# A change to a kernel

A Trainium2 kernel in raw Bass. Each change is traced through the code before it is run; then its result is given, and at the end why.

## The inputs

From the reference program:

~~~python
D_MODEL = 1024
BATCH = 1
SEQ = 512
DEPTH = 2
CHUNK = 64
EPS = 1e-6
GLA_HEADS = 4
GLA_DK = 64
GLA_DV = 128
GLA_GATE_RANK = 16
GLA_GATE_TAU = 16.0
GLA_QK = GLA_HEADS * GLA_DK
GLA_V = GLA_HEADS * GLA_DV
GDN_HEADS = 4
GDN_DK = 128
GDN_DV = 128
GDN_CONV = 4
GDN_QK = GDN_HEADS * GDN_DK
GDN_V = GDN_HEADS * GDN_DV
GDN_QKV = 2 * GDN_QK + GDN_V
AB_SPLITS = [GLA_QK, GLA_QK, GLA_V, GLA_GATE_RANK, GLA_V, GDN_QKV, GDN_HEADS, GDN_HEADS, GDN_V]
AB_IN = sum(AB_SPLITS)
AB_MIX = GLA_V + GDN_V
SWA_Q_HEADS = 16
SWA_KV_HEADS = 4
SWA_GROUP = SWA_Q_HEADS // SWA_KV_HEADS
SWA_HEAD_DIM = 64
WINDOW = 128
WIN_CHUNKS = WINDOW // CHUNK
ROPE_THETA = 10000.0
SWA_SPLITS = [SWA_Q_HEADS * SWA_HEAD_DIM, SWA_KV_HEADS * SWA_HEAD_DIM, SWA_KV_HEADS * SWA_HEAD_DIM]
SWA_IN = sum(SWA_SPLITS)
SWA_OUT = SWA_Q_HEADS * SWA_HEAD_DIM
N_EXPERTS = 16
N_GROUPS = 4
EXPERTS_PER_GROUP = N_EXPERTS // N_GROUPS
TOPK_GROUPS = 1
TOP_K = 2
D_EXPERT = 512
N_EVEN = (DEPTH + 1) // 2
~~~

The reference program's inputs, by name, type and shape:

~~~text
x: float32 [1, 512, 1024]
c: float32 [1, 1024]
positions: int32 [1, 512]
router_w: float32 [1024, 16]
router_bias: float32 [16]
ada_w: float32 [2, 1024, 6144]
ada_b: float32 [2, 6144]
norm_mix: float32 [2, 1024]
norm_ffn: float32 [2, 1024]
ab_w_in: float32 [1, 1024, 3608]
gla_gate_w2: float32 [1, 16, 256]
gla_gate_b: float32 [1, 256]
gla_norm: float32 [1, 128]
gdn_conv: float32 [1, 4, 1536]
gdn_a_log: float32 [1, 4]
gdn_dt_bias: float32 [1, 4]
gdn_norm: float32 [1, 128]
ab_w_out: float32 [1, 1024, 1024]
swa_w_in: float32 [1, 1024, 1536]
swa_q_norm: float32 [1, 64]
swa_k_norm: float32 [1, 64]
swa_sinks: float32 [1, 16]
swa_w_out: float32 [1, 1024, 1024]
moe_w_gate: float32 [2, 16, 1024, 512]
moe_w_up: float32 [2, 16, 1024, 512]
moe_w_down: float32 [2, 16, 512, 1024]
~~~

## The kernel

This version passes the check below. Parts that the changes do not touch are left out, as marked.

~~~python
from contextlib import ExitStack
import concourse.bass as bass
import numpy as np
from concourse import mybir
P = 128
SEQ, D = 512, 1024
TT = SEQ // P
KD = D // P
CHUNK = 64
EPS = 1e-6
HEADS = 4
GLA_DK, DV = 64, 128
RANK = 16
QW, NQ, NKV, HD = 1024, 16, 4, 64
NE, NGRP, FF = 16, 4, 512
RING = 4
# ... lines 17 to 23 stand in the diff
NPAR = 1088
F32 = mybir.dt.float32
I32 = mybir.dt.int32
U32 = mybir.dt.uint32
F32R = mybir.dt.float32r
ALU = mybir.AluOpType
ACT = mybir.ActivationFunctionType
AX = mybir.AxisListType
C_GA = 2 * HEADS * GLA_DK + HEADS * DV
C_ZA = C_GA + RANK
C_QKVB = C_ZA + HEADS * DV
C_AB = C_QKVB + 3 * HEADS * DV
C_ZB = C_AB + 2 * HEADS
DESC_TOP = 1000.0
ROUND = 1.5 * 2.0 ** 23
TURN = (6.28125, 0.0019340515136718750, float(2 * np.pi - 6.28125 - 0.0019340515136718750))
PI_BELOW = 3.1415925
CONST_WIDTHS = [
    ("tri", P), ("later", P), ("strict_bias", P), ("incl_bias", P), ("lev", 6 * P), ("in_chunk", 2 * P),
    ("ident", P), ("ones", P), ("before", P), ("iota", P), ("swa_bias", 2 * 192),
    ("inv_freq", 32), ("desc16", 16), ("desc48", 48), ("which", 16), ("entry", 8),
]
CONST_AT, _n = {}, 0
for _name, _w in CONST_WIDTHS:
    CONST_AT[_name] = (_n, _w)
    _n += _w
NCONST = _n
NEARLY = CONST_AT["ident"][0]
def constants():
    j, i = np.arange(P)[:, None], np.arange(P)[None, :]
    same = (j // CHUNK) == (i // CHUNK)
    c = {
        "ident": j == i, "tri": same & (j <= i), "later": same & (j > i),
        "strict_bias": np.where(same & (j < i), 0.0, NEG), "incl_bias": np.where(same & (j <= i), 0.0, NEG),
        "ones": np.ones((P, P)), "before": j < i, "iota": np.broadcast_to(i, (P, P)),
        "inv_freq": np.broadcast_to((10000.0 ** (-np.arange(32) / 32))[None, :], (P, 32)),
        "desc16": np.broadcast_to(16.0 - np.arange(16)[None, :], (P, 16)),
        "desc48": np.broadcast_to(DESC_TOP - np.arange(48)[None, :], (P, 48)),
        "which": np.broadcast_to(np.arange(16)[None, :], (P, 16)),
        "entry": np.concatenate([2.0 * (P * np.arange(TT)[None, :] + j) + n + 1 for n in range(2)], axis=1),
    }
    lev = []
    for n in range(6):
        s = 1 << n
        lev.append(((i // (2 * s)) == (j // (2 * s))) & ((i // s) % 2 == 1) & ((j // s) % 2 == 0))
    c["lev"] = np.concatenate(lev, axis=1)
    c["in_chunk"] = np.concatenate([np.broadcast_to(j // CHUNK == n, (P, P)) for n in range(2)], axis=1)
    q, k = np.arange(P)[:, None], np.arange(192)[None, :]
    seen = (k // CHUNK == q // CHUNK) | (k // CHUNK == q // CHUNK + 1)
    c["swa_bias"] = np.concatenate([np.where(seen & (k >= CHUNK), 0.0, NEG), np.where(seen, 0.0, NEG)], axis=1)
    out = np.zeros((P, NCONST), np.float32)
    for name, (a, w) in CONST_AT.items():
        out[:, a:a + w] = c[name].astype(np.float32)
    return out
class Steps:
    def __init__(self, sem, names, credit=0):
        self.sem, self.names, self.n, self.credit, self.k = sem, list(names), len(names), credit, 0
    def at(self, t, name):
        return (t + self.credit) * self.n + self.names.index(name) + 1
    def one(self, name):
        assert self.names[self.k % self.n] == name, (self.names[self.k % self.n], name)
        self.k += 1
        return 1
def build_block(nc, a, out):
    ctx = ExitStack()
    with ctx:
        def sem(name):
            return ctx.enter_context(nc.semaphore(name))
        def sb(name, shape, dt=F32):
            return ctx.enter_context(nc.sbuf_tensor(name, shape, dt))
        AREAS = [("ring", [P, RING, KD, 512]), ("x", [P, TT, D]), ("hT", [P, KD, SEQ]), ("early_mod", [P, NEARLY + 6 * D]),
                 ("const", [P, NCONST - NEARLY]), ("par", [P, NPAR]), ("work", [P, NWORK])]
        start = (nc.sbuf_base + 63) // 64 * 64
        sb("slab", [P, sum(int(np.prod(shape[1:])) for _, shape in AREAS) + 16])
        area, area_r = {}, {}
        for name, shape in AREAS:
            area[name] = nc.alloc_sbuf_tensor_at(name, shape, F32, offset=start)
            area_r[name] = nc.alloc_sbuf_tensor_at(name + "_r", shape, F32R, offset=start)
            start += 4 * int(np.prod(shape[1:]))
        ring, x, hT, early_mod, const, par, work = (area[name] for name, _ in AREAS)
        mod = early_mod[:, NEARLY:NEARLY + 6 * D]
        ovl_i = sb("ovl_i", [P, 32], I32)
        row_i, dest_i = (sb(n_, [P, 64], I32) for n_ in ("row_i", "dest_i"))
        row_over, dest_over = (sb(n_, [P, 1], I32) for n_ in ("row_over", "dest_over"))
        h_rows = [nc.dram_tensor(f"h_rows{l}", (SEQ, D), F32).ap() for l in range(2)]
        y_rows = [nc.dram_tensor(f"y_rows{l}", (2 * SEQ, D), F32).ap() for l in range(2)]
        pos_i = sb("pos_i", [P, TT], I32)
        ps = ctx.enter_context(nc.psum_tensor("ps", [P, 8, 512], F32))
        def cst(name, lo=0, n=None):
            o, w = CONST_AT[name]
            n = w if n is None else n
            if o < NEARLY:
                return early_mod[:, o + lo:o + lo + n]
            return const[:, o - NEARLY + lo:o - NEARLY + lo + n]
        top = {"par": 0, "work": 0}
        def carve(which, *shape, rounded=False):
            n = int(np.prod(shape))
            t = (area_r if rounded else area)[which]
            o = top[which]
            top[which] = o + n
            assert top[which] <= (NPAR if which == "par" else NWORK), (which, top[which])
            v = t[:, o:o + n]
            if len(shape) == 2:
                v = v.rearrange("p (a b) -> p a b", a=shape[0])
            elif len(shape) == 3:
                v = v.rearrange("p (a b c) -> p a b c", a=shape[0], b=shape[1])
            elif len(shape) == 4:
                v = v.rearrange("p (a b c d) -> p a b c d", a=shape[0], b=shape[1], c=shape[2])
            return v
        def bank(b, *shape):
            v = ps[:, b, :]
            if len(shape) == 2:
                v = v[:, 0:shape[0] * shape[1]].rearrange("p (a b) -> p a b", a=shape[0])
            elif len(shape) == 3:
                v = v[:, 0:shape[0] * shape[1] * shape[2]].rearrange("p (a b c) -> p a b c", a=shape[0], b=shape[1])
            return v
        ident = cst("ident")
# ... lines 141 to 170 left out
        out_written = sem("out_written")
# ... lines 172 to 211 left out
        MAT_PE = Steps(sem("gdn_mat_pe"), [f"{n}{t}" for t in tiles for n in ("rows", "kk")] + [f"x0{t}" for t in tiles])
# ... lines 213 to 218 left out
        GDP_PE = Steps(sem("gdn_prep_pe"), ["rows", "kq", "kv", "uw"])
        GDP_ACT = Steps(sem("gdn_prep_act"), ["exp", "eq", "wT"])
        GDP_DVE = Steps(sem("gdn_prep_dve"), ["rep", "d", "qk", "qd", "ku", "kb", "vb", "u"])
        GDN_DVE = Steps(sem("gdn_dve"), ["vn0", "s0", "vn1", "s1", "zg", "var", "n1", "n2", "n3", "rstd", "on"])
        GDN_ACT = Steps(sem("gdn_act"), ["ss", "ln", "rs"])
        GDO_ACT = Steps(sem("gdn_out_act"), ["oT"])
        GDN_PE = Steps(sem("gdn_pe"), ["ws0", "o0", "up0", "ws1", "o1", "up1"])
        GDO_PE = Steps(sem("gdn_out_pe"), ["oT"])
        outp_pe = Steps(sem("outp_pe"), ["job"])
        outp_dve = Steps(sem("outp_dve"), ["tmp", "x"])
        ROPE_DVE = Steps(sem("rope_dve"), ["pos", "ang", "k1", "k2", "r1", "r2", "r3", "r", "c1", "c2", "c3", "c"])
        ROPE_ACT = Steps(sem("rope_act"), ["sin", "cos"])
        QK_ACT = Steps(sem("qk_act"), ["sq", "ln", "exp"])
        QT_ACT = Steps(sem("qt_act"), ["q"])
        QK_DVE = Steps(sem("qk_dve"), ["ss", "var", "n1", "n2", "n3", "rstd", "a", "b", "c", "rope"])
        QT_DVE = Steps(sem("kt_dve"), ["k"])
        QK_POOL = Steps(sem("qk_pool"), ["c"])
        QK_PE = Steps(sem("qk_pe"), ["q", "k"])
        SCO_PE = Steps(sem("scores_pe"), [f"s{n}" for n in range(8)])
        SCO_DVE = Steps(sem("scores_dve"), [f"s{n}" for n in range(8)] + ["max", "m", "nm", "es"])
        SCO_ACT = Steps(sem("scores_act"), ["es", "exp"])
        VAL_PE = Steps(sem("values_pe"), ["t0"] + [x_ for n in range(1, 8) for x_ in (f"t{n}", f"v{n - 1}")] + ["v7", "oT"])
        VAL_DVE = Steps(sem("values_dve"), ["den", "rec", "o"])
        VAL_ACT = Steps(sem("values_act"), [f"t{n}" for n in range(8)] + ["oT"])
        RT_DVE = Steps(sem("router_dve"), ["e1", "sc", "sel", "pairs", "top", "low", "second", "gs", "gmax", "geq", "gw",
                                           "gmw", "gmask", "goff", "selm", "max1", "eq1", "w1", "mw1", "mk1", "selm2",
                                           "max2", "eq2", "w2", "mw2", "mk2", "mk", "l1", "l2", "l3", "place", "prod",
                                           "red", "wsum", "wrec", "wgt", "spread", "far", "dest", "rows", "fl", "key", "top8",
                                           "nov", "ent", "enti", "ei", "ovl"])
        RT_PE = Steps(sem("router_pe"), ["logits", "turned", "pos", "tab"])
        RT_ACT = Steps(sem("router_act"), ["exp"])
        chunks = [(0, 0), (0, 1)]
        for e_ in range(1, NE):
            chunks += [(e_, 0), (e_, 1), (e_ - 1, 2)]
        chunks.append((NE - 1, 2))
        chunk_of = {ew: m for m, ew in enumerate(chunks)}
        PART = "gud"
        def both(name):
            return [name + "a", name + "b"]
        def expert_names():
            pe_, act_, dve_ = ["t0"], both("hg0") + both("hu0") + ["xh0"], both("lg0") + both("lu0") + ["xl0"]
            for e in range(NE):
                pe_ += both(f"g{e}") + ([f"ht{e - 1}"] if e else []) + both(f"u{e}") + ([f"t{e + 1}"] if e + 1 < NE else [])
                pe_ += both(f"d{e - 1}") if e else []
                act_ += (both(f"hu{e}") if e else []) + ([f"y{e - 2}"] if e >= 2 else []) + [f"sg{e}"]
                act_ += [f"hh{e - 1}"] + both(f"hd{e - 1}") if e else []
                act_ += [f"hg{e + 1}a", f"xh{e + 1}", f"hg{e + 1}b"] if e + 1 < NE else []
                dve_ += both(f"lu{e}") + [f"hl{e - 1}"] + both(f"ld{e - 1}") if e else []
                dve_ += ([f"lg{e + 1}a"] if e + 1 < NE else []) + [f"he{e}"]
                dve_ += [f"xl{e + 1}", f"lg{e + 1}b"] if e + 1 < NE else []
            e = NE - 1
            pe_ += [f"ht{e}"] + both(f"d{e}")
            act_ += both(f"hd{e}") + [f"y{e - 1}", f"hh{e}", f"y{e}"]
# ... lines 272 to 282 left out
        CMB_DVE = Steps(sem("combine_dve"), [f"{n}{t}" for t in range(TT) for n in ("y", "x")])
# ... lines 284 to 287 left out
        yt_in = [sem(f"yt_in{t}") for t in range(TT)]
# ... lines 289 to 291 left out
        moe_done = sem("moe_done")
        experts_through = sem("experts_through")
        n_chunks = {"ada": 12, "ab": 8, "abo": 2, "moe": 0, "swa": 3, "swo": 2}
        order = [("ada", 0), ("ab", 0), ("abo", 0), ("moe", 0), ("ada", 1), ("swa", 1), ("swo", 1), ("moe", 1)]
# ... lines 296 to 307 left out
        def rows(w, n):
            return w.rearrange("(k p) f -> p k f", p=P)[:, :, n]
        h = carve("work", TT, D)
        cond_high, cond_low = (area_r["work"][:, o:o + D].rearrange("p (k m) -> p k m", k=KD) for o in (0, 3 * D))
        gain1, gain2 = h[:, 1], h[:, 2]
        junk_wide = work[:, NWORK - D:NWORK]
# ... lines 314 to 317 left out
        gaT = carve("work", SEQ)
# ... lines 319 to 341 left out
        spare = ring[:, 2:4].rearrange("p s k f -> p (s k f)")
        at, lev_at, xx, pm = (spare[:, 2048 * n:2048 * n + 2048].rearrange("p (t a b) -> p t a b", t=TT, a=HEADS) for n in range(4))
        prep = spare[:, 0:6144].rearrange("p (n s a b) -> p n s a b", n=6, s=2, a=HEADS)
        u_b, wt_b, qd_b, qkt = (prep[:, n] for n in range(4))
        ku_b = spare[:, 4096:6144].rearrange("p (s c a b) -> p s c a b", s=2, c=2, a=HEADS)
# ... lines 347 to 349 left out
        qkvT = carve("work", 12, 3 + SEQ)
# ... lines 351 to 371 left out
        kTz = carve("work", NKV, 2, CHUNK + SEQ)
# ... lines 373 to 384 left out
        xg = [work[:, D * n:D * n + D] for n in range(2)]
        yb = [work[:, D * n:D * n + D] for n in (2, 3)]
        top["work"] = TT * D
        hx_tmp = work[:, TT * D:TT * D + D]
# ... lines 389 to 401 left out
        logitsT = work[0:NE, xT_at:xT_at + SEQ]
        one_of = work[:, sg_at:sg_at + 8 * P].rearrange("p (j s) -> p j s", j=8)
        col_of = work[:, xT_at + SEQ:xT_at + 2 * SEQ].rearrange("p (j s) -> p j s", j=8)
# ... lines 405 to 419 left out
        red = carve("work", 3, 2, TT)
        fl = carve("work", 3, NE)
        key = carve("work", 3, NE)
        top8 = carve("work", 8)
        ent = carve("work", 8)
        nov = carve("work", 1)
        r_far = carve("work", 64)
# ... lines 427 to 434 left out
        yt = [hT.rearrange("p k f -> p (k f)")[:, 2 * D * n:2 * D * n + 2 * D] for n in range(2)]
        yt += [work[:, far_slot + 2 * D * n:far_slot + 2 * D * n + 2 * D] for n in range(2)]
# ... lines 437 to 449 left out
        def quarter(i):
            c, w, at_ = split_chunks[i // 4]
            k = slice(2 * (i % 4), 2 * (i % 4) + 2)
            high = area_r["work"][:, at_ + D * (i % 3):at_ + D * (i % 3) + D].rearrange("p (k f) -> p k f", k=2)
# ... lines 454 to 487 left out
        def rotations(multiply, t, which):
            for n in which:
# ... lines 490 to 496 left out
        def _(sp):
            def load(c, dst, src):
                if c >= RING:
                    sp.wait_ge(chunk_used, c - RING + 1)
                sp.dma_start(dst, src).then_inc(chunk_in[c % RING], 16)
            def load_columns(key, w, starts):
                for n, lo in enumerate(starts):
                    c = first[key] + n
                    load(c, slot(c), rows(w, slice(lo, lo + 512)))
            sp.dma_start(cond, a["c_cols"]).then_inc(cond_in, 16)
            load_columns(("ada", 0), a["ada_w"][0], range(0, 6 * D, 512))
            for n, lo in enumerate(AB_COLS):
                c = first[("ab", 0)] + n
                if n == 1:
                    if c >= RING:
                        sp.wait_ge(chunk_used, c - RING + 1)
                    sp.dma_start(slot(c)[:, :, 0:RANK], rows(a["ab_w_in"][0], slice(C_GA, C_GA + RANK))
                                 ).then_inc(small_in, 16)
                    load(c, slot(c)[:, :, RANK:RANK + 8], rows(a["ab_w_in"][0], slice(C_AB, C_AB + 8)))
                else:
                    load(c, slot(c), rows(a["ab_w_in"][0], slice(lo, lo + 512)))
            load_columns(("abo", 0), a["ab_w_out"][0], range(0, D, 512))
            def experts(l):
                c0 = first[("moe", l)]
                ws_ = [a["moe_w_gate"][l], a["moe_w_up"][l], a["moe_w_down"][l]]
                for m, (e, w) in enumerate(chunks):
                    s = m % MSLOTS
                    if m < RING:
                        sp.wait_ge(chunk_used, c0 + m - RING + 1)
                        if l == 0 and m == 0:
                            sp.wait_ge(phase_done, 9)
                    elif m == RING:
                        sp.wait_ge(RT_PE.sem, RT_PE.at(l, "logits"))
                    elif m == RING + 1:
                        sp.wait_ge(phase_done, 3 * (4 if l == 0 else 8))
                    else:
                        sp.wait_ge(ME_PE[l].sem, ME_PE[l].at(0, half_name(m - MSLOTS, 1)))
                    sp.dma_start(moe_slot[l][s], expert_src(ws_[w][e])).then_inc(moe_in[s], 16)
                sp.wait_ge(RT_DVE.sem, RT_DVE.at(l, "ovl"))
                n_over = sp.value_load(ovl_i[0:1, 8:9], min_val=0, max_val=MAXOVER)
                with sp.Fori(0, MAXOVER) as j:
                    e = sp.value_load(ovl_i[0:1, bass.ds(j, 1)], min_val=0, max_val=NE - 1)
                    with sp.If(n_over > j):
                        sp.wait_ge(OV_PE[l].sem, OV_PE[l].at(j - 1, "db"))
                        for w in range(3):
# ... lines 542 to 548 stand in the diff
            load_columns(("ada", 1), a["ada_w"][1], range(0, 6 * D, 512))
# ... lines 550 to 556 stand in the diff
        @block.gpsimd
        def _(pool):
            def param(dst, src):
                nc.gpsimd.dma_start(dst, src).then_inc(params_in, 16)
            def bc(v):
                return v.partition_broadcast(P)
            def pool_tt(out, in0, in1):
                return nc.gpsimd.tensor_tensor(out, in0, in1, ALU.mult)
            def gather(l, buf, rows_, landed):
                nc.gpsimd.indirect_dma_start(xg[buf], None, h_rows[l], bass.IndirectOffsetOnAxis(rows_, 0),
                                             bounds_check=SEQ - 1, oob_is_err=False).then_inc(landed, 16)
            def scatter(l, buf, rows_, landed):
                nc.gpsimd.indirect_dma_start(y_rows[l], bass.IndirectOffsetOnAxis(rows_, 0), yb[buf], None,
                                             bounds_check=2 * SEQ - 1, oob_is_err=False).then_inc(landed, 16)
            def scaled(buf):
                return nc.gpsimd.tensor_tensor(yb[buf], yb[buf], mod[:, 5 * D:6 * D], ALU.mult)
            def put_rows(l):
                for t in range(TT):
                    pool.wait_ge(TN_DVE.sem, TN_DVE.at(TT * l + t, "h"))
                    nc.gpsimd.dma_start(h_rows[l][P * t:P * t + P, :], h[:, t]).then_inc(h_out, 16)
            def experts(l):
                S, G = ME_PE[l], ME_POOL[l]
                put_rows(l)
                pool.wait_ge(h_out, 16 * TT * (l + 1))
                pool.wait_ge(RT_DVE.sem, RT_DVE.at(l, "rows"))
                for e in range(2):
                    gather(l, e, row_i[:, e:e + 1], xg_in[e])
                def put(e):
                    pool.wait_ge(ME_ACT[l].sem, ME_ACT[l].at(0, f"y{e}"))
                    scaled(e % 2).then_inc(G.sem, G.one(f"m{e}"))
                    pool.wait_ge(G.sem, G.at(0, f"m{e}"))
                    scatter(l, e % 2, dest_i[:, e:e + 1], y_out[e % 2])
                for e in range(2, NE):
                    pool.wait_ge(S.sem, S.at(0, f"t{e - 2}"))
                    gather(l, e % 2, row_i[:, e:e + 1], xg_in[e % 2])
                    if e >= 4:
                        put(e - 4)
                for e in range(NE - 4, NE):
                    put(e)
# ... lines 596 to 613 left out
                pool.sem_inc(moe_done, 1)
            def norm_shift(s):
                for t in (1, 3):
                    pool.wait_ge(norm_dve.sem, norm_dve.at(s, f"hx{t}"))
                    nc.gpsimd.tensor_tensor(h[:, t], h[:, t], mod[:, 0:D], ALU.add).then_inc(norm_pool.sem, norm_pool.one(f"h{t}"))
# ... lines 619 to 651 left out
        def _(pe):
# ... lines 653 to 661 left out
            def ada(l):
                pe.wait_ge(rep_dve.sem, rep_dve.at(l, "rep"))
                for n in range(12):
# ... lines 665 to 667 left out
                    for q in range(4):
# ... lines 669 to 676 left out
                        else:
# ... lines 678 to 680 left out
                            ins = mm(bank(n % 4), cst("ones")[0:1, :], mod[0:1, 512 * n:512 * n + 512], start=False, stop=True)
# ... lines 682 to 701 left out
            def project_ab():
                pe.wait_ge(norm_act.sem, norm_act.at(0, "ev3"))
                pe.wait_ge(norm_dve.sem, norm_dve.at(0, "ev3"))
                def sums(ct):
                    pe.wait_ge(conv_act.sem, conv_act.at(ct, "sq"))
                    for t in range(TT):
                        ins = mm(bank(5, TT, 8)[:, t, ct:ct + 1], conv_sq[:, ct % 2, cols(t)], cst("ones", 0, 1),
# ... lines 709 to 740 left out
            def gla_gates():
# ... lines 742 to 750 left out
                for t in range(TT):
                    g = gate_g[:, 256 * t:256 * t + 256]
                    for f in range(2):
                        mm(bank(4 + t)[:, cols(f)], g[:, cols(f)], cst("tri"), start=True, stop=True)
                    ins = mm(bank(4 + t)[:, 256:512], cst("later"), g, start=True, stop=True)
# ... lines 756 to 808 left out
            def gdn_pre():
                pe.wait_ge(PRE_DVE.sem, PRE_DVE.at(0, "g"))
                gf = g_b.rearrange("p t h -> p (t h)")
                for n, m in enumerate((cst("tri"), cst("later"), cst("in_chunk", 0, P), cst("in_chunk", P, P))):
# ... lines 813 to 816 left out
            def gdn_inverses():
                for t in range(TT):
                    pe.wait_ge(MAT_DVE.sem, MAT_DVE.at(0, f"rep{t}"))
                    for hd in range(HEADS):
                        mm(bank(t)[:, cols(hd)], xx[:, t, hd], cst("tri"), start=True, stop=False)
                        ins = mm(bank(t)[:, cols(hd)], xt[:, t, hd], ident, start=False, stop=True)
                    ins.then_inc(MAT_PE.sem, MAT_PE.one(f"rows{t}"))
# ... lines 824 to 850 left out
            def gdn_prep(t):
# ... lines 852 to 854 left out
                for hd in range(HEADS):
                    mm(bank(1)[:, cols(hd)], rep[:, 0, hd], cst("tri"), start=True, stop=False)
                    ins = mm(bank(1)[:, cols(hd)], rep[:, 1, hd], ident, start=False, stop=True)
                ins.then_inc(GDP_PE.sem, GDP_PE.one("rows"))
# ... lines 859 to 877 left out
                pe.wait_ge(GDN_DVE.sem, GDN_DVE.at(t, "on"))
# ... lines 879 to 891 left out
                    pe.wait_ge(GDN_DVE.sem, GDN_DVE.at(t - 1, "on"))
# ... lines 893 to 1019 left out
            def router(l):
# ... lines 1021 to 1030 left out
                for t in range(TT):
                    for u in range(t + 1):
                        mm(bank(2, TT, NE)[:, t], cst("before") if u == t else cst("ones"), mk[:, u], start=(u == 0), stop=(u == t))
                for u in range(TT):
                    ins = mm(bank(2)[:, 64:64 + NE], cst("ones"), mk[:, u], start=(u == 0), stop=(u == TT - 1))
                ins.then_inc(RT_PE.sem, RT_PE.one("pos"))
                pe.wait_ge(RT_DVE.sem, RT_DVE.at(l, "spread"))
# ... lines 1038 to 1168 left out
        def _(act):
# ... lines 1170 to 1233 left out
            def project_ab():
# ... lines 1235 to 1237 left out
                def conv(ct):
                    act.wait_ge(conv_dve.sem, conv_dve.at(ct, "t3"))
                    f(qkvT[:, ct, 3:3 + SEQ], conv_t[:, ct % 2], ACT.Silu).then_inc(conv_act.sem, conv_act.one("silu"))
# ... lines 1241 to 1243 left out
                    f(conv_sq[:, ct % 2], qkvT[:, ct, 3:3 + SEQ], ACT.Square).then_inc(conv_act.sem, conv_act.one("sq"))
                for n in range(8):
                    for q in range(4):
                        if 4 * n + q + 2 < 32:
                            high_part(q0 + 4 * n + q + 2)
                        if q == 3:
                            for t in range(TT):
                                j, kind = 4 * n + t, AB_KIND[n]
                                if emptied[j][0] == "s":
# ... lines 1253 to 1264 left out
                                    else:
                                        ins = f(qkvT[:, j - 12, 3:3 + SEQ], src)
# ... lines 1267 to 1391 left out
            def experts(l):
# ... lines 1393 to 1400 left out
                def high_parts(e, w, which=(0, 1)):
                    for half in which:
# ... lines 1403 to 1444 left out
                act.sem_inc(O.sem, O.n)
                with act.Fori(0, MAXOVER) as j:
                    with act.If(n_over > j):
                        def over_high(w, half):
                            f(highs[(2 * w + half) % MHIGHS], moe_slot[l][w][:, 2048 * half:2048 * half + 2048]
                              ).then_inc(O.sem, O.one("h" + PART[w] + "ab"[half]))
                        act.wait_ge(over_in[l], 48 * j + 48)
                        act.wait_ge(S.sem, S.at(0, f"d{NE - 1}b"))
                        act.wait_ge(OP.sem, OP.at(j - 1, "db"))
                        over_high(0, 0)
                        over_high(0, 1)
                        over_high(1, 0)
                        act.wait_ge(OP.sem, OP.at(j, "t"))
                        f(xT[:, 0], ps[:, X_BANK:X_BANK + 2].rearrange("p b (k n) -> p (b k) n", k=4)).then_inc(O.sem, O.one("xh"))
                        over_high(1, 1)
                        over_high(2, 0)
                        act.wait_ge(OP.sem, OP.at(j, "gb"))
                        f(sg, bank(GATE_BANK), ACT.Silu).then_inc(O.sem, O.one("sg"))
                        over_high(2, 1)
                        act.wait_ge(OP.sem, OP.at(j, "ht"))
                        f(heT[:, 0], bank(TURN_BANK, 4, P)).then_inc(O.sem, O.one("hh"))
                        act.wait_ge(OP.sem, OP.at(j, "db"))
# ... lines 1467 to 1472 stand in the diff
            ada(0)
            norm(0)
            project_ab()
            nc.scalar.drain().then_inc(phase_done, 1)
            act.wait_ge(phase_done, 3 * 1)
            gla()
            nc.scalar.drain().then_inc(phase_done, 1)
            act.wait_ge(phase_done, 3 * 2)
            gdn_pre()
            gdn_inverses()
            gdn_prep(0)
            gdn_solve(0)
            for t in range(TT):
                gdn(t)
            put_output_b(TT - 1)
            act.drain().then_inc(phase_done, 1)
            act.wait_ge(phase_done, 3 * 3)
            norm_tiles(0)
# ... lines 1491 to 1496 stand in the diff
            norm(1)
            project_swa()
            nc.scalar.drain().then_inc(phase_done, 1)
            act.wait_ge(phase_done, 3 * 6)
            swa()
            nc.scalar.drain().then_inc(phase_done, 1)
            act.wait_ge(phase_done, 3 * 7)
            norm_tiles(1)
# ... lines 1505 to 1510 stand in the diff
            v = nc.vector
            def newton(st, r, y, vr, t1, last="rstd"):
                v.tensor_tensor(t1, y, y, ALU.mult).then_inc(st.sem, st.one("n1"))
                dve.wait_ge(st.sem, st.at(r, "n1"))
                v.tensor_tensor(t1, t1, vr, ALU.mult).then_inc(st.sem, st.one("n2"))
                dve.wait_ge(st.sem, st.at(r, "n2"))
                v.tensor_scalar(t1, t1, -0.5, 1.5, ALU.mult, ALU.add).then_inc(st.sem, st.one("n3"))
                dve.wait_ge(st.sem, st.at(r, "n3"))
                v.tensor_tensor(y, y, t1, ALU.mult).then_inc(st.sem, st.one(last))
                dve.wait_ge(st.sem, st.at(r, last))
            def ada(l):
                if l == 0:
                    dve.wait_ge(cond_act.sem, cond_act.at(0, "exp"))
                    v.tensor_scalar(junk_wide[:, KD:2 * KD], junk_wide[:, 0:KD], 1.0, None, ALU.add).then_inc(cond_dve.sem, cond_dve.one("e1"))
                    dve.wait_ge(cond_dve.sem, cond_dve.at(0, "e1"))
                    v.reciprocal(junk_wide[:, 2 * KD:3 * KD], junk_wide[:, KD:2 * KD]).then_inc(cond_dve.sem, cond_dve.one("rec"))
                    dve.wait_ge(cond_dve.sem, cond_dve.at(0, "rec"))
                    v.tensor_tensor(cond, cond, junk_wide[:, 2 * KD:3 * KD], ALU.mult).then_inc(cond_dve.sem, cond_dve.one("silu"))
                    dve.wait_ge(cond_dve.sem, cond_dve.at(0, "silu"))
                wide = cond.unsqueeze(2).to_broadcast([P, KD, P])
                v.tensor_copy(cond_high, wide).then_inc(rep_dve.sem, rep_dve.one("high"))
                dve.wait_ge(rep_dve.sem, rep_dve.at(l, "high"))
# ... lines 1533 to 1538 left out
                def scale_rows(name, lo, g, n):
                    dve.wait_ge(ada_dve.sem, ada_dve.at(12 * l + n, "mod"))
                    s = mod[:, lo:lo + D]
                    v.scalar_tensor_tensor(out=s, in0=s, scalar=1.0, in1=g, op0=ALU.add, op1=ALU.mult).then_inc(amod_dve.sem, amod_dve.one(name))
                    dve.wait_ge(amod_dve.sem, amod_dve.at(l, name))
                for n in range(12):
                    if l == 1 and n == 3:
                        rope_angles()
                    if n == 7:
                        dve.wait_ge(gains_in[l], 32)
                        scale_rows("a1", D, gain1, 3)
# ... lines 1550 to 1555 left out
                    if n == 11:
                        scale_rows("a2", 4 * D, gain2, 9)
# ... lines 1558 to 1564 left out
            def variance(s):
                dve.wait_ge(norm_act.sem, norm_act.at(s, "ss3"))
                v.tensor_scalar(var[:], ss[:], 1.0 / D, EPS, ALU.mult, ALU.add).then_inc(norm_dve.sem, norm_dve.one("var"))
# ... lines 1568 to 1571 left out
            def norm(s):
                shift, scale = mod[:, 0:D], mod[:, D:2 * D]
                for t in range(TT):
                    v.scalar_tensor_tensor(out=h[:, t], in0=x[:, t], scalar=rstd[:, t:t + 1], in1=scale,
                                           op0=ALU.mult, op1=ALU.mult).then_inc(norm_dve.sem, norm_dve.one(f"hx{t}"))
                    if t % 2 == 0:
                        dve.wait_ge(norm_dve.sem, norm_dve.at(s, f"hx{t}"))
                        v.tensor_tensor(h[:, t], h[:, t], shift, ALU.add).then_inc(norm_dve.sem, norm_dve.one(f"h{t}"))
# ... lines 1580 to 1590 left out
            def project_ab():
# ... lines 1592 to 1597 left out
                def conv(ct):
# ... lines 1599 to 1602 left out
                    v.tensor_scalar(acc, qkvT[:, ct, 0:SEQ], conv_w[:, ct, 0:1], None, ALU.mult).then_inc(conv_dve.sem, conv_dve.one("t0"))
                    dve.wait_ge(conv_dve.sem, conv_dve.at(ct, "t0"))
                    for k in range(1, 4):
                        v.scalar_tensor_tensor(out=acc, in0=qkvT[:, ct, k:k + SEQ], scalar=conv_w[:, ct, k:k + 1],
                                               in1=acc, op0=ALU.mult, op1=ALU.add).then_inc(conv_dve.sem, conv_dve.one(f"t{k}"))
                        dve.wait_ge(conv_dve.sem, conv_dve.at(ct, f"t{k}"))
                for n in range(8):
                    for q in range(4):
                        if 4 * n + q + 2 < 32:
                            low_part(q0 + 4 * n + q + 2)
                        if q == 3:
                            for t in range(TT):
                                j, kind = 4 * n + t, AB_KIND[n]
                                if emptied[j][0] == "v":
# ... lines 1617 to 1621 left out
                                    elif kind[0] == "f":
                                        dst = qkvT[:, j - 12, 3:3 + SEQ]
# ... lines 1624 to 1654 left out
            def gla():
# ... lines 1656 to 1658 left out
                mask = cst("tri").bitcast(U32).unsqueeze(1).to_broadcast([P, HEADS, P])
# ... lines 1660 to 1696 left out
                ins.then_inc(st.sem, st.one("on"))
            def gdn_pre():
# ... lines 1699 to 1713 left out
                v.tensor_scalar(lq, ssk[:, :, 0:4], -0.5, float(-0.5 * np.log(DV)), ALU.mult, ALU.add).then_inc(D_.sem, D_.one("lq"))
# ... lines 1715 to 1726 left out
            def level(l):
                return cst("lev", P * l, P).unsqueeze(1).to_broadcast([P, HEADS, P])
            def gdn_inverses():
# ... lines 1730 to 1732 left out
                for t in range(TT):
                    dve.wait_ge(MAT_PE.sem, MAT_PE.at(0, f"rows{t}"))
                    for hd in range(HEADS):
                        ins = v.scalar_tensor_tensor(out=pm[:, t, hd], in0=bank(t)[:, cols(hd)], scalar=colj[:, t, hd:hd + 1],
                                                     in1=cst("strict_bias"), op0=ALU.add, op1=ALU.add)
# ... lines 1738 to 1762 left out
            def gdn_prep_decays(t):
                S, b = GDP_DVE, t % 2
                dve.wait_ge(GDP_PE.sem, GDP_PE.at(t, "rows"))
                for hd in range(HEADS):
                    ins = v.scalar_tensor_tensor(out=ex[:, hd], in0=bank(1)[:, cols(hd)], scalar=colj[:, t, hd:hd + 1],
                                                 in1=cst("incl_bias"), op0=ALU.add, op1=ALU.add)
# ... lines 1769 to 1826 left out
            def norm_tile(l, t):
                u = TT * l + t
                shift, scale = mod[:, 3 * D:4 * D], mod[:, 4 * D:5 * D]
                c = slice(t, t + 1)
                dve.wait_ge(TN_ACT.sem, TN_ACT.at(u, "ss"))
                v.tensor_scalar(var[:, c], ss[:, c], 1.0 / D, EPS, ALU.mult, ALU.add).then_inc(TN_DVE.sem, TN_DVE.one("var"))
# ... lines 1833 to 1838 left out
                v.tensor_tensor(by_turn(h[:, t], KD), hx_tmp.rearrange("p (q k) -> p q k", k=KD), shift.rearrange("p (q k) -> p q k", k=KD), ALU.add
# ... lines 1840 to 1843 left out
            def project_out(l):
                if l == 0:
                    dve.wait_ge(x_again, 16)
                for t in range(TT):
                    for n in range(2):
                        g = mod[:, 2 * D + 512 * n:2 * D + 512 * n + 512]
# ... lines 1850 to 1873 left out
            def rope_angles():
# ... lines 1875 to 1879 left out
                v.tensor_tensor(rang, posf.unsqueeze(2).to_broadcast([P, TT, 32]),
                                   cst("inv_freq").unsqueeze(1).to_broadcast([P, TT, 32]), ALU.mult).then_inc(R.sem, R.one("ang"))
                dve.wait_ge(R.sem, R.at(0, "ang"))
                v.tensor_scalar(rk, rang, float(1 / (2 * np.pi)), ROUND, ALU.mult, ALU.add).then_inc(R.sem, R.one("k1"))
# ... lines 1884 to 1894 left out
                v.tensor_scalar(rc, rr, float(np.pi / 2), None, ALU.add).then_inc(R.sem, R.one("c1"))
                dve.wait_ge(R.sem, R.at(0, "c1"))
                v.tensor_scalar(rk, rc, PI_BELOW, -float(2 * np.pi), ALU.is_gt, ALU.mult).then_inc(R.sem, R.one("c2"))
# ... lines 1898 to 1936 left out
            def weigh(t):
# ... lines 1938 to 1940 left out
                bias = cst("swa_bias", 192 if t else 0, 192).unsqueeze(1).to_broadcast([P, 2, 192])
# ... lines 1942 to 1973 left out
            def router(l):
# ... lines 1975 to 1979 left out
                def first_of_max(src, n, names, mask):
# ... lines 1981 to 1984 left out
                    v.tensor_tensor(tmp, src, over(r_t, n), ALU.is_equal).then_inc(R.sem, R.one(eqn))
                    dve.wait_ge(R.sem, R.at(l, eqn))
                    v.tensor_tensor(tmp, tmp, cst("desc16", 0, n).unsqueeze(1).to_broadcast([P, TT, n]), ALU.mult).then_inc(R.sem, R.one(wn))
# ... lines 1988 to 1990 left out
                    v.tensor_tensor(mask, tmp, over(r_u, n), ALU.is_equal).then_inc(R.sem, R.one(mn))
# ... lines 1992 to 2034 left out
                v.tensor_scalar(r_lev, pos, float(SLOTS), None, ALU.is_ge).then_inc(R.sem, R.one("l1"))
                for n, name in ((2, "l2"), (3, "l3")):
                    dve.wait_ge(R.sem, R.at(l, f"l{n - 1}"))
                    v.scalar_tensor_tensor(out=flat(r_lev), in0=bank(2)[:, 0:64], scalar=float(n * SLOTS), in1=flat(r_lev), op0=ALU.is_ge, op1=ALU.add
                                           ).then_inc(R.sem, R.one(name))
                dve.wait_ge(R.sem, R.at(l, "l3"))
                v.scalar_tensor_tensor(out=flat(r_row), in0=flat(r_lev), scalar=-float(SLOTS), in1=bank(2)[:, 0:64], op0=ALU.mult, op1=ALU.add)
                v.scalar_tensor_tensor(out=r_col, in0=r_lev, scalar=float(NE), in1=cst("which").unsqueeze(1).to_broadcast([P, TT, NE]),
                                       op0=ALU.mult, op1=ALU.add).then_inc(R.sem, R.one("place"))
                dve.wait_ge(R.sem, R.at(l, "place"))
                pick(0, r_row)
                pick(1, r_col).then_inc(R.sem, R.one("prod"))
                dve.wait_ge(R.sem, R.at(l, "prod"))
                v.tensor_reduce(red.rearrange("p a n t -> p (a n t)"), prod.rearrange("p a n t e -> p (a n t) e"), AX.X, ALU.add).then_inc(R.sem, R.one("red"))
                dve.wait_ge(R.sem, R.at(l, "red"))
                at_row, at_col, weight = (red[:, n].rearrange("p n t -> p (n t)") for n in range(3))
                v.tensor_tensor(one_of, cst("iota").unsqueeze(1).to_broadcast([P, 8, P]),
                                at_row.unsqueeze(2).to_broadcast([P, 8, P]), ALU.is_equal)
                v.tensor_tensor(col_of, cst("iota", 0, 64).unsqueeze(1).to_broadcast([P, 8, 64]),
                                at_col.unsqueeze(2).to_broadcast([P, 8, 64]), ALU.is_equal)
                v.tensor_tensor(r_t, red[:, 2, 0], red[:, 2, 1], ALU.add).then_inc(R.sem, R.one("wsum"))
                dve.wait_ge(R.sem, R.at(l, "wsum"))
                v.reciprocal(r_u, r_t).then_inc(R.sem, R.one("wrec"))
                v.tensor_tensor(entries[:, :, 0], col_of, cst("entry").unsqueeze(2).to_broadcast([P, 8, 64]), ALU.mult)
                dve.wait_ge(R.sem, R.at(l, "wrec"))
                v.tensor_tensor(red[:, 2], red[:, 2], r_u.unsqueeze(1).to_broadcast([P, 2, TT]), ALU.mult).then_inc(R.sem, R.one("wgt"))
                dve.wait_ge(R.sem, R.at(l, "wgt"))
                v.tensor_tensor(entries[:, :, 1], col_of, weight.unsqueeze(2).to_broadcast([P, 8, 64]), ALU.mult).then_inc(R.sem, R.one("spread"))
                dve.wait_ge(RT_PE.sem, RT_PE.at(l, "tab"))
                v.tensor_scalar(r_far, bank(0)[:, 0:64], 0.0, float(FAR), ALU.is_equal, ALU.mult).then_inc(R.sem, R.one("far"))
                dve.wait_ge(R.sem, R.at(l, "far"))
                v.scalar_tensor_tensor(out=dest_i[:], in0=bank(0)[:, 0:64], scalar=-1.0, in1=r_far, op0=ALU.add, op1=ALU.add).then_inc(R.sem, R.one("dest"))
                dve.wait_ge(R.sem, R.at(l, "dest"))
                v.tensor_copy(wsl, bank(0)[:, 64:128])
                v.tensor_scalar(row_i[:], dest_i[:], 1, None, ALU.logical_shift_right).then_inc(R.sem, R.one("rows"))
                for s_ in range(3):
                    ins = v.tensor_scalar(fl[:, s_], bank(2)[:, 64:64 + NE], float(SLOTS * (s_ + 1)), None, ALU.is_gt)
                ins.then_inc(R.sem, R.one("fl"))
                dve.wait_ge(R.sem, R.at(l, "fl"))
                flf, keyf = (w.rearrange("p s e -> p (s e)") for w in (fl, key))
                v.tensor_tensor(keyf, flf, cst("desc48"), ALU.mult).then_inc(R.sem, R.one("key"))
                dve.wait_ge(R.sem, R.at(l, "key"))
                v.max(top8, keyf).then_inc(R.sem, R.one("top8"))
                dve.wait_ge(R.sem, R.at(l, "top8"))
                v.tensor_reduce(nov, flf, AX.X, ALU.add).then_inc(R.sem, R.one("nov"))
                dve.wait_ge(R.sem, R.at(l, "nov"))
                v.tensor_scalar(ent, top8, -1.0, DESC_TOP, ALU.mult, ALU.add).then_inc(R.sem, R.one("ent"))
                dve.wait_ge(R.sem, R.at(l, "ent"))
                v.tensor_scalar(ovl_i[:, 16:24], ent, float(3 * NE - 1), None, ALU.min).then_inc(R.sem, R.one("enti"))
                dve.wait_ge(R.sem, R.at(l, "enti"))
                v.tensor_scalar(ovl_i[:, 0:8], ovl_i[:, 16:24], 15, None, ALU.bitwise_and).then_inc(R.sem, R.one("ei"))
                dve.wait_ge(R.sem, R.at(l, "ei"))
                v.tensor_copy(ovl_i[:, 8:9], nov).then_inc(R.sem, R.one("ovl"))
                dve.wait_ge(R.sem, R.at(l, "ovl"))
            def experts(l):
                S, SA, SV = ME_PE[l], ME_ACT[l], ME_DVE[l]
                def low_part(m, half):
                    name = half_name(m, half)
                    dve.wait_ge(SA.sem, SA.at(0, "h" + name))
                    v.tensor_tensor(half_of(l, m, half, True), half_of(l, m, half), highs[(2 * m + half) % MHIGHS].bitcast(F32),
                                    ALU.subtract).then_inc(SV.sem, SV.one("l" + name))
                def low_parts(e, w, which=(0, 1)):
                    for half in which:
# ... lines 2098 to 2132 left out
                with dve.Fori(0, MAXOVER) as j:
                    e = dve.value_load(ovl_i[0:1, bass.ds(j + 16, 1)], min_val=0, max_val=3 * NE - 1)
                    with dve.If(n_over > j):
# ... lines 2136 to 2142 left out
                        v.tensor_copy(row_over[:], row_i[:, bass.ds(e + NE, 1)])
                        v.tensor_copy(dest_over[:], dest_i[:, bass.ds(e + NE, 1)])
# ... lines 2145 to 2159 left out
                C = CMB_DVE
                for t in range(TT):
                    dve.wait_ge(yt_in[t], 16 * (l + 1))
                    v.tensor_tensor(x[:, t], x[:, t], yt[t][:, 0:D], ALU.add).then_inc(C.sem, C.one(f"y{t}"))
                    dve.wait_ge(C.sem, C.at(l, f"y{t}"))
                    v.tensor_tensor(x[:, t], x[:, t], yt[t][:, D:2 * D], ALU.add).then_inc(C.sem, C.one(f"x{t}"))
# ... lines 2166 to 2218 left out
def laid_out(inputs):
    r = {k: np.ascontiguousarray(v) for k, v in inputs.items()}
    r["c_cols"] = np.ascontiguousarray(r.pop("c").reshape(KD, P).T)
    r["conv_cols"] = np.ascontiguousarray(r.pop("gdn_conv").reshape(4, 12, P).transpose(2, 1, 0).reshape(P, 48))
    r["pos_cols"] = np.ascontiguousarray(r.pop("positions").reshape(TT, P).T)
    r["consts"] = constants()
    return r
def kernel(**inputs):
# ... lines 2227 to 2230 left out
    for name, v in laid_out(inputs).items():
        arrays[f"in_{name}_dram"] = v
        a[name] = nc.dram_tensor(f"in_{name}_dram", v.shape, mybir.dt.from_np(v.dtype), kind="ExternalInput").ap()
    out = nc.dram_tensor("out_0_dram", (1, SEQ, D), F32, kind="ExternalOutput").ap()
    build_block(nc, a, out)
    return run_bass_kernel_spmd(nc, [arrays], core_ids=[0]).results[0]["out_0_dram"]
~~~

## The check

Each version is built for the chip and then run in the instruction-level simulator with its race detector on. The run must end, and the outputs must be finite and agree with the reference within bounds. A version can fail by a data race, a semaphore race, a deadlock, NaN or inf, wrong values, a read of memory that it has not written, or a refusal by the build. The simulator fills memory that was never written with NaN and refuses most reads of bytes that still belong to an earlier tile. The race detector takes semaphore waits and drains, with what follows from them, as order. Queue order serves between TensorE's matmuls and transposes, except in the row-tile case below; on another engine it does not order a compute instruction's write after an earlier compute instruction's read, whatever the distance. It also counts as data races, when nothing orders them, two engines on one PSUM bank and 32-partition quadrant, reads included; two matmuls from different row tiles of one tiling mode into one bank and quadrant; and two Pool instructions in which different Q7 cores both read or both write the same 16 partitions, the cores being counted from each operand's start partition. A wait on an engine's compute instruction covers its earlier compute instructions. Most reads of SBUF or PSUM bytes last written under another tensor's name are refused, padding included.

## Change 1, to the kernel above

~~~diff
--- before.py
+++ after.py
@@ -17,7 +17,7 @@
 SLOTS = 128
 MSLOTS = 6
 MHIGHS = 5
-FAR = 4194304
+FAR = 65536
 MAXOVER = (2 * SEQ - 1) // SLOTS
 NEG = -1e30
 NWORK = 18540
@@ -542,7 +542,7 @@
                             sp.wait_ge(ME_PE[l].sem, ME_PE[l].at(0, half_name(3 * NE - MSLOTS + w, 1)))
                             sp.dma_start(moe_slot[l][w], expert_src(ws_[w][e])).then_inc(over_in[l], 16)
                 sp.wait_ge(moe_done, l + 1)
-                for t in range(TT):
+                for t in range(0, TT, 2):
                     sp.dma_start(yt[t], y_rows[l].rearrange("(t p k) d -> t p (k d)", p=P, k=2)[t]).then_inc(yt_in[t], 16)
             experts(0)
             sp.wait_ge(experts_through, 1)
@@ -550,7 +550,7 @@
             load_columns(("swa", 1), a["swa_w_in"][0], (QW, 0, 512))
             load_columns(("swo", 1), a["swa_w_out"][0], range(0, D, 512))
             experts(1)
-            for t in range(TT):
+            for t in range(0, TT, 2):
                 sp.wait_ge(CMB_DVE.sem, CMB_DVE.at(1, f"x{t}"))
                 sp.dma_start(out[0, P * t:P * t + P, :], x[:, t]).then_inc(out_written, 16)
             sp.wait_ge(out_written, 16 * TT)
@@ -1467,6 +1467,14 @@
                         act.wait_ge(y_out[0], 16 * (NE // 2) * (l + 1))
                         act.wait_ge(OV_POOL[l].sem, OV_POOL[l].at(j - 1, "out"))
                         f(yb[0], ps[:, Y_BANK:Y_BANK + 2].rearrange("p a b -> p (a b)")).then_inc(O.sem, O.one("y"))
+            def odd_rows(l):
+                act.wait_ge(moe_done, l + 1)
+                for t in range(1, TT, 2):
+                    nc.scalar.dma_start(yt[t], y_rows[l].rearrange("(t p k) d -> t p (k d)", p=P, k=2)[t]).then_inc(yt_in[t], 16)
+            def odd_outputs():
+                for t in range(1, TT, 2):
+                    act.wait_ge(CMB_DVE.sem, CMB_DVE.at(1, f"x{t}"))
+                    nc.scalar.dma_start(out[0, P * t:P * t + P, :], x[:, t]).then_inc(out_written, 16)
             nc.scalar.dma_start(const[:], a["consts"][:, NEARLY:NCONST]).then_inc(const_in, 16)
             act.wait_ge(cond_in, 16)
             f(junk_wide[:, 0:KD], cond, ACT.Exp, scale=-1.0).then_inc(cond_act.sem, cond_act.one("exp"))
@@ -1491,6 +1499,7 @@
             nc.scalar.drain().then_inc(phase_done, 1)
             act.wait_ge(phase_done, 3 * 4)
             experts(0)
+            odd_rows(0)
             nc.scalar.drain().then_inc(phase_done, 1)
             act.wait_ge(phase_done, 3 * 5)
             ada(1)
@@ -1505,6 +1514,8 @@
             nc.scalar.drain().then_inc(phase_done, 1)
             act.wait_ge(phase_done, 3 * 8)
             experts(1)
+            odd_rows(1)
+            odd_outputs()
             nc.scalar.drain().then_inc(phase_done, 1)
         @block.vector
         def _(dve):
~~~

### Trace

Step 1. The hunks in order.
- `FAR` goes from 4194304 to 65536. It is visible in the `r_far` line and reaches `dest_i`, `row_i`, `dest_over`, `row_over`, and so the indirect DMAs.
- The SP loads of `yt[t]` in `experts(l)` now cover t = 0, 2 only. They touch `y_rows[l]`, `yt[0]`, `yt[2]`, `yt_in[0]` and `yt_in[2]`.
- The SP output stores cover t = 0, 2. They touch `x[:, t]`, `out` and `out_written`. The wait for `16 * TT` stays.
- Two new Activation helpers, `odd_rows` and `odd_outputs`, cover t = 1, 3.
- `odd_rows(0)` is called after `experts(0)` and before the drain that precedes phase 5.
- `odd_rows(1)` and `odd_outputs()` are called after `experts(1)` and before the final drain.

Step 2. Does an empty slot still fall outside the bounds? `v.tensor_scalar(r_far, bank(0)[:, 0:64], 0.0, float(FAR), ALU.is_equal, ALU.mult)` gives 65536 where the table is 0 and 0 elsewhere. The next line computes 0 - 1 + 65536 = 65535, exact in fp32 and in int32. `scatter` has `bounds_check=2 * SEQ - 1` = 1023, and 65535 exceeds it. `row_i` is 65535 >> 1 = 32767, and `gather` has `bounds_check=SEQ - 1` = 511, so that exceeds it too. Both carry `oob_is_err=False`, so both rows are skipped.

Step 3. Can a real entry be confused with an empty one? "entry" runs from 2*(0)+0+1 = 1 to 2*511+1+1 = 1024. A filled slot gives r_far = 0 and dest from 0 to 1023, with row from 0 to 511. Nothing real reaches 65535. The indices are I32 tiles, so 65535 does not turn negative. The largest byte offset formed would be 32767*4096, about 134 million, or 65535*4096, about 268 million. Both fit in 31 bits, whereas the old values did not. The overflow copies `row_over` and `dest_over` take the same numbers. Another use of `FAR` in omitted lines cannot be seen.

Step 4. Is each tile loaded exactly once per layer? SP takes `range(0, TT, 2)` = 0, 2 and Activation takes `range(1, TT, 2)` = 1, 3. The vector engine waits `dve.wait_ge(yt_in[t], 16 * (l + 1))` per t. Each `yt_in[t]` gets 16 in layer 0 and 16 in layer 1, always from one issuer, with one DMA in flight on it. Values are 16, then 32, so the counts agree.

Step 5. Are the scattered rows in DRAM before Activation reads them? The read of `y_rows[l]` follows `act.wait_ge(moe_done, l + 1)`, and `pool.sem_inc(moe_done, 1)` ends the Pool's experts. The Pool waits on `y_out` that precede it are in lines 596 to 613, left out. Activation's gate is the same event and value as the gate SP retains, so the new reader has the same ordering with the scatters.

Step 6. Do the new writers hit bytes still in use? `yt[1]` is `hT` words 2048 to 4095, since 2*D*1 = 2048. `yt[3]` is `work` at `far_slot + 2048` to `far_slot + 4095`. Activation queue order must not be counted, because a DMA runs apart from earlier ACTIVATEs. The last listed Activation item is `y{e}` for e = 15, and `put(15)` on the Pool does `pool.wait_ge(ME_ACT[l].sem, ME_ACT[l].at(0, f"y{e}"))` before `moe_done`. A wait on y15 covers Activation's earlier instructions. y15 in turn consumes PE's d15 output, which covers PE's matmuls and the DVE low parts that they used. In an overflow trip the Activation block ends in `O.one("y")`. Its Pool consumer is in left-out lines, which also serve SP's write of `yt[0]` and `yt[2]`. The printed chain supplies order for the ordinary path.

Step 7. Could a former SP write into those areas race now that a different queue writes them? If a `moe_slot` lies in the far area, SP's expert load raises `moe_in[s]` and is consumed by the split passes before y15. That chain reaches `moe_done` too, so the write after write is ordered by semaphores. The overflow loads go to `moe_slot[l][w]` with w = 0 to 2 and end in `over_in`, which Activation waits on at `48 * j + 48`.

Step 8. After layer 0, who next writes `hT` or the far area? Activation drains and adds to `phase_done`, then waits for 15. The drain need not cover the DMA's landing, but the vector engine's own combine waits on all four `yt_in` and reads the tiles. Activation's later work is behind `phase_done` 15, which needs the vector engine's share. `experts_through` is incremented in lines not shown. SP's loads after it go to `ring`, not to a yt tile.

Step 9. Is there a cycle in layer 0? Activation now waits for `moe_done` >= 1 before its drain. `moe_done` needs the Pool, which needs Activation's y15 or its overflow y, all issued inside `experts(0)` before `odd_rows(0)`. The vector engine's combine needs `yt_in[1]` and `yt_in[3]`, issued by Activation with no wait on the combine. No loop closes.

Step 10. Is there a cycle in layer 1? `odd_rows(1)` issues both loads before `odd_outputs` waits. `CMB_DVE.at(1, "x1")` is 8 + 4 = 12 and x3 is 16. To reach 12, the vector engine needs tiles 0 and 1, from SP and Activation, both issued earlier. SP issues its two loads in `experts(1)` before its waits for x0 (10) and x2 (14). Everything proceeds.

Step 11. Can different increments meet a wait? `out_written` gets 32 from SP's stores and 32 from Activation's, and the single wait is for 64. The total is exactly 64, so partial completions in any mix cannot satisfy it early. `moe_done` is waited for at 1 by Activation; the second Pool increment follows layer 1's y values from Activation, which come after that wait. A `yt_in` increment in layer 1 comes after the vector engine passed layer 0's wait through the phase counter.

Step 12. Are the stores themselves right and legal? `x[:, t]` is read after x{t} completes, and nothing printed writes x afterwards. Each store covers rows 128t to 128t+127, so t = 1 and 3 fill 128 to 255 and 384 to 511, disjoint from SP's. `nc.scalar.dma_start` on plain fp32 copies without a cast or transpose is a permitted hardware-generated DMA by the Trainium skill's DMA page. SP's final wait holds the kernel until Activation's stores have landed. Space does not change.

Step 13. Weighing. The riskiest new access is Activation's DMA write of `yt[3]` and `yt[1]` over bytes that the experts used, closed by `act.wait_ge(moe_done, l + 1)`. The sentinel remains far above both bounds. The remaining doubt is hidden uses of `FAR` and the hidden Pool tail. The version is forecast to pass.

Verdict before the run: it passes the check (chance of passing: 91 in 100).

### Result

The version passed the check. It also gave the right result on a Trainium2 chip.

## Why change 1 passed

A near version failed with a data race:

~~~text
RaceCondition: Single-core race (core 0)
WRITE(y_rows0) without proper synchronization with prior op WRITE(y_rows0) that updates y_out0 to 16, but this WRITE only waited on y_out0 >= 0. Both are SDMA packets (numbered per (queue, engine) ring, over the whole run, in the order their producers registered them): prior is packet #26 on SWDGE queue 0 (qPoolDynamic) engine 8; current is packet #28 on SWDGE queue 0 (qPoolDynamic) engine 8: same ring (engine 8), but no packet from #26 up to (not including) #28 carries DMB or WB, and a bit on the later packet itself orders nothing before it. Remedy: DMB or WB on the earlier packet (or one bet [cut]
[cut]
~~~

From that version to this one (the hunks that bear on the fault; 4 others are left out):

~~~diff
--- before.py
+++ after.py
@@ -18,4 +18,5 @@
 MSLOTS = 6
 MHIGHS = 5
+FAR = 65536
 MAXOVER = (2 * SEQ - 1) // SLOTS
 NEG = -1e30
@@ -60,5 +61,4 @@
         "desc48": np.broadcast_to(DESC_TOP - np.arange(48)[None, :], (P, 48)),
         "which": np.broadcast_to(np.arange(16)[None, :], (P, 16)),
-        "spare": 2.0 * SEQ + 1 + np.broadcast_to(j, (P, 8)),
         "entry": np.concatenate([2.0 * (P * np.arange(TT)[None, :] + j) + n + 1 for n in range(2)], axis=1),
     }
@@ -107,5 +107,5 @@
         row_over, dest_over = (sb(n_, [P, 1], I32) for n_ in ("row_over", "dest_over"))
         h_rows = [nc.dram_tensor(f"h_rows{l}", (SEQ, D), F32).ap() for l in range(2)]
-        y_rows = [nc.dram_tensor(f"y_rows{l}", (2 * SEQ + P, D), F32).ap() for l in range(2)]
+        y_rows = [nc.dram_tensor(f"y_rows{l}", (2 * SEQ, D), F32).ap() for l in range(2)]
         pos_i = sb("pos_i", [P, TT], I32)
         ps = ctx.enter_context(nc.psum_tensor("ps", [P, 8, 512], F32))
@@ -543,6 +543,6 @@
                             sp.dma_start(moe_slot[l][w], expert_src(ws_[w][e])).then_inc(over_in[l], 16)
                 sp.wait_ge(moe_done, l + 1)
-                for t in range(TT):
-                    sp.dma_start(yt[t], y_rows[l][0:2 * SEQ, :].rearrange("(t p k) d -> t p (k d)", p=P, k=2)[t]).then_inc(yt_in[t], 16)
+                for t in range(0, TT, 2):
+                    sp.dma_start(yt[t], y_rows[l].rearrange("(t p k) d -> t p (k d)", p=P, k=2)[t]).then_inc(yt_in[t], 16)
             experts(0)
             sp.wait_ge(experts_through, 1)
@@ -551,5 +551,5 @@
             load_columns(("swo", 1), a["swa_w_out"][0], range(0, D, 512))
             experts(1)
-            for t in range(TT):
+            for t in range(0, TT, 2):
                 sp.wait_ge(CMB_DVE.sem, CMB_DVE.at(1, f"x{t}"))
                 sp.dma_start(out[0, P * t:P * t + P, :], x[:, t]).then_inc(out_written, 16)
@@ -565,8 +565,8 @@
             def gather(l, buf, rows_, landed):
                 nc.gpsimd.indirect_dma_start(xg[buf], None, h_rows[l], bass.IndirectOffsetOnAxis(rows_, 0),
-                                             bounds_check=SEQ - 1).then_inc(landed, 16)
+                                             bounds_check=SEQ - 1, oob_is_err=False).then_inc(landed, 16)
             def scatter(l, buf, rows_, landed):
                 nc.gpsimd.indirect_dma_start(y_rows[l], bass.IndirectOffsetOnAxis(rows_, 0), yb[buf], None,
-                                             bounds_check=2 * SEQ + P - 1).then_inc(landed, 16)
+                                             bounds_check=2 * SEQ - 1, oob_is_err=False).then_inc(landed, 16)
             def scaled(buf):
                 return nc.gpsimd.tensor_tensor(yb[buf], yb[buf], mod[:, 5 * D:6 * D], ALU.mult)
@@ -1468,4 +1468,12 @@
                         act.wait_ge(OV_POOL[l].sem, OV_POOL[l].at(j - 1, "out"))
                         f(yb[0], ps[:, Y_BANK:Y_BANK + 2].rearrange("p a b -> p (a b)")).then_inc(O.sem, O.one("y"))
+            def odd_rows(l):
+                act.wait_ge(moe_done, l + 1)
+                for t in range(1, TT, 2):
+                    nc.scalar.dma_start(yt[t], y_rows[l].rearrange("(t p k) d -> t p (k d)", p=P, k=2)[t]).then_inc(yt_in[t], 16)
+            def odd_outputs():
+                for t in range(1, TT, 2):
+                    act.wait_ge(CMB_DVE.sem, CMB_DVE.at(1, f"x{t}"))
+                    nc.scalar.dma_start(out[0, P * t:P * t + P, :], x[:, t]).then_inc(out_written, 16)
             nc.scalar.dma_start(const[:], a["consts"][:, NEARLY:NCONST]).then_inc(const_in, 16)
             act.wait_ge(cond_in, 16)
@@ -2062,12 +2073,10 @@
                 v.tensor_tensor(entries[:, :, 1], col_of, weight.unsqueeze(2).to_broadcast([P, 8, 64]), ALU.mult).then_inc(R.sem, R.one("spread"))
                 dve.wait_ge(RT_PE.sem, RT_PE.at(l, "tab"))
-                v.tensor_scalar(r_far, bank(0)[:, 0:64], 0.0, cst("spare", 0, 1), ALU.is_equal, ALU.mult).then_inc(R.sem, R.one("far"))
+                v.tensor_scalar(r_far, bank(0)[:, 0:64], 0.0, float(FAR), ALU.is_equal, ALU.mult).then_inc(R.sem, R.one("far"))
                 dve.wait_ge(R.sem, R.at(l, "far"))
                 v.scalar_tensor_tensor(out=dest_i[:], in0=bank(0)[:, 0:64], scalar=-1.0, in1=r_far, op0=ALU.add, op1=ALU.add).then_inc(R.sem, R.one("dest"))
                 dve.wait_ge(R.sem, R.at(l, "dest"))
                 v.tensor_copy(wsl, bank(0)[:, 64:128])
-                v.tensor_scalar(row_i[:], dest_i[:], 1, None, ALU.logical_shift_right).then_inc(R.sem, R.one("shift"))
-                dve.wait_ge(R.sem, R.at(l, "shift"))
-                v.tensor_scalar(row_i[:], row_i[:], float(SEQ - 1), None, ALU.min).then_inc(R.sem, R.one("rows"))
+                v.tensor_scalar(row_i[:], dest_i[:], 1, None, ALU.logical_shift_right).then_inc(R.sem, R.one("rows"))
                 for s_ in range(3):
                     ins = v.tensor_scalar(fl[:, s_], bank(2)[:, 64:64 + NE], float(SLOTS * (s_ + 1)), None, ALU.is_gt)
~~~

The change is most exposed at the empty expert slots, whose sentinel it shrinks. `float(FAR)` makes their `dest_i` 65535 and `row_i` 32767. `bounds_check=2 * SEQ - 1` (1023) and `bounds_check=SEQ - 1` (511), each with `oob_is_err=False`, skip them. Filled slots carry distinct values 0 to 1023, one per token and choice, so scatters of different experts never name one row and need no mutual order.

The near version had no skip. "spare" is 1025 + j, giving destination 1024 + j, a real row because `y_rows` had `2 * SEQ + P` rows and the bound was `2 * SEQ + P - 1`. Every expert with an empty slot in partition j then wrote the same dump row. The message reports a write of `y_rows0` against an earlier one that takes `y_out0` to 16, with `y_out0 >= 0` waited. The pair is likely the scatters of experts 0 and 1, on `y_out[0]` and `y_out[1]`.

The deciding rule is in both message and skill page: two DMAs on one ring that write the same rows are not ordered without a completion wait. The split loads hold separately: both issuers wait on `moe_done`, each `yt_in[t]` has one issuer, and `out_written` totals 64 from four stores.

The trace in hindsight. The forecast was right. Steps 2 and 3 decided it: 65535 and 32767 exceed 1023 and 511, and real entries stay within 0 to 1023. The trace never asked whether scatters of different experts could share a row, the risk the near version shows, so the skip's main benefit went unnamed.

Step 8 is false: "SP's loads after it go to `ring`, not to a yt tile". `experts(1)` follows and also loads `moe_slot[1]`, `yt[0]` and `yt[2]`.

Steps 5 to 8 rested on left-out lines (the Pool tail, PE's expert code, slot placement, `experts_through`). The pass settles these doubts for the simulator on the paths that ran, and the chip result was right as well.

To carry over. When the sentinel for empty scatter slots changes, check that it stays beyond `bounds_check` with `oob_is_err=False`. If it lands on a real dump row, scatters from different experts can write that row with no order between them.
